# A change to a kernel

A Trainium2 kernel in raw Bass. Each change is traced through the code before it is run; then its result is given, and at the end why.

## The inputs

From the reference program:

~~~python
D_MODEL = 1024
BATCH = 1
SEQ = 512
DEPTH = 2
DEC_BATCH = 8
DEC_SEQ = 8
PAST_LEN = 256
PAGE_SIZE = 128
POOL_WIDTH = D_MODEL // 4
POOL_WINDOWS = (2, 4, 8, 16)
POOL_GROUP_W = POOL_WIDTH // len(POOL_WINDOWS)
POOL_KEEP = max(POOL_WINDOWS) - 1
GMLP_WIDTH = D_MODEL // 4
GMLP_GROUPS = 4
GMLP_GROUP_W = GMLP_WIDTH // GMLP_GROUPS
CHUNK = 128
N_HEADS = 8
HEAD_DIM = 64
N_KV_HEADS = 2
GQA = N_HEADS // N_KV_HEADS
NSA_WIDTH = N_HEADS * HEAD_DIM
ROT_DIM = HEAD_DIM // 4
ROPE_THETA = 500000.0
CMP_LEN = 32
CMP_STRIDE = 16
CMP_HIDDEN = 2 * HEAD_DIM
SEL_LEN = 64
SEL_TOPN = 16
WINDOW = 512
Q_BLOCK = 128
N_EXPERTS = 16
N_EXPERT_GROUPS = 4
EXPERTS_PER_GROUP = N_EXPERTS // N_EXPERT_GROUPS
TOP_K = 2
D_EXPERT = D_MODEL // 4
DN_ALPHA = (2 * DEPTH) ** 0.25
DN_BETA = (8 * DEPTH) ** -0.25
LN_EPS = 1e-5
NEG_INF = -1e30
FORCE = 1e9
IN_SPLITS = (POOL_WIDTH, GMLP_WIDTH, GMLP_WIDTH, NSA_WIDTH, 6 * N_KV_HEADS * HEAD_DIM, 3 * N_HEADS, 3 * D_MODEL)
~~~

## The kernel

This version passes the check below. Parts that the changes do not touch are left out, as marked.

~~~python
from contextlib import ExitStack
import numpy as np
import concourse.bass as bass
from concourse import mybir
F32 = mybir.dt.float32
F32R = mybir.dt.float32r
I32 = mybir.dt.int32
BF16 = mybir.dt.bfloat16
ALU = mybir.AluOpType
ACT = mybir.ActivationFunctionType
AX = mybir.AxisListType
D, SEQ, L = 1024, 512, 2
B, TS, PAST, PAGE = 8, 8, 256, 128
NS = B * TS
TOK = SEQ + NS
KT_D = D // 128
NT = SEQ // 128
TILES = [128] * NT + [NS]
NTT = len(TILES)
WIN = (2, 4, 8, 16)
KEEP = 15
HD, NH, NKV, GQA = 64, 8, 2, 4
CL, CS = 32, 16
HID = 128
E, EG, FE = 16, 4, 256
N_POOL = B * (PAST // PAGE) * 5 // 4
ALPHA = (2 * L) ** 0.25
EPS = 1e-5
NEG = -1e30
Q0, KV0, A0, V0, G0, TM = 0, 512, 1280, 1536, 1792, 1816
NCH = 4
CW = TM // NCH
# ... lines 33 to 38 left out
MAXCH = 24
SLOTS = MAXCH * 128
# ... lines 41 to 45 left out
               ("chunk", 32), ("gm", 128), ("gms", 64), ("blk", 4), ("rowhead", 4), ("mhalf", NTT), ("gsel", 256), ("lane", 128), ("row1", 1), ("tile128", 2 * NTT),
# ... lines 47 to 57 left out
def constants():
# ... lines 59 to 87 left out
    for w in WIN:
# ... lines 89 to 92 left out
        sb, sr = np.arange(B * KEEP) // KEEP, np.arange(B * KEEP) % KEEP - KEEP
# ... lines 94 to 107 left out
    put("chunk", np.tile(np.arange(32), (128, 1)))
# ... lines 109 to 111 left out
    put("rowhead", (r % 32 // 8)[:, None] == np.arange(4)[None])
    put("mhalf", np.full((128, NTT), -0.5))
    put("lane", np.tile(r, (128, 1)))
# ... lines 115 to 121 stand in the diff
    gs = np.zeros((64, 2, 128))
    for g in range(2):
        for p in range(128):
# ... lines 125 to 130 stand in the diff
    def after(self, ins):
# ... lines 132 to 154 stand in the diff
        k.x = sb("x", [128, NTT, D])
        k.xT, k.xT_low = two_types(nc, ctx, "xT", [128, KT_D, TOK])
        k.oT, k.oT_low = two_types(nc, ctx, "oT", [128, KT_D, TOK])
        k.pt = sb("page_ids", [1, B * PAST // PAGE], I32)
        k.mk = sb("mask16", [128, 6 * 128], BF16)
        k.rk = sb("count16", [128, 2, 128], BF16)
        k.wr = sb("w_router", [128, KT_D, E])
# ... lines 162 to 180 stand in the diff
                k.KT = sp("KT", [128, 2, SEQ])
                k.KTs = sp("KT_sample", [128, 2, NS])
# ... lines 183 to 189 left out
                k.s = {n: k.small[:, lo:hi] for n, (lo, hi) in _S.items()}
# ... lines 191 to 197 stand in the diff
            k.w_hi, k.w_lo = sem("gate_up_high"), sem("gate_up_low")
            merge(k)
            experts(k)
            nums = [s.num for s in k.sems]
# ... lines 202 to 223 stand in the diff
    pages_in, const_in, pages_sorted = sem("cmp_pages_in"), sem("constants_in"), sem("cmp_pages_sorted")
    pe_in = sem("cmp_pe_in")
    unit_done, z_done, z_out = sem("z_unit_done"), sem("z_done"), sem("z_out")
    z_cleared, x_restored = sem("z_cleared"), sem("xT_restored")
    roped, t_done, t_out = sem("roped"), sem("t_done"), sem("t_out")
# ... lines 229 to 233 left out
    d_done, d_out, mix_done, mix_out, y_done, y_out = (sem("pool_d_done"), sem("pool_d_out"), sem("mix_done"),
# ... lines 235 to 242 left out
                                           sem("cmp_prob_ready"))
# ... lines 244 to 263 stand in the diff
            spool = se("pool_state", [128, 256])
            pe_rows = se("pe_rows", [128, 2, CL // 2])
            pages = [k.qT[:, :, :].rearrange("p i s -> p (i s)").rearrange("p (h v t) -> p h v t", h=NKV, v=2),
                     se("cmp_pages_b", [128, NKV, 2, 512])[:, :, :, :]]
# ... lines 268 to 274 stand in the diff
            u1 = se("u1", [128, 4, UW])
        dT = k.oT[:, 0:2, :]
        spare = k.oT[:, 4:8, :].rearrange("p a t -> p (a t)")
        bx, bt, hid = (spare[:, n * 4 * NB:(n + 1) * 4 * NB].rearrange("p (n m) -> p n m", n=4) for n in range(3))
# ... lines 279 to 285 stand in the diff
            cp = sl("cmp_probs", [128, NT, NH, 32])
# ... lines 287 to 289 left out
        block = ctx.enter_context(nc.Block())
# ... lines 291 to 295 left out
        TH = TOK // 2
# ... lines 297 to 316 left out
        def columns(n):
            kind, t, i, br = units[n]
# ... lines 319 to 327 left out
        @block.sync
        def _(sp):
            for u in range(NU):
# ... lines 331 to 345 stand in the diff
            sp.dma_start(io["o_pool_s"][l, :, 0:KEEP - TS, :], io["state_pool"][l, :, TS:KEEP, :]).then_inc(k.stored, 16)
            sp.wait_ge(roped, 2)
            for n, (op, os) in enumerate([("o_cmp_p", "o_cmp_s"), ("o_sel_p", "o_sel_s"), ("o_win_p", None)]):
                cols = slice(KV0 + 256 * n, KV0 + 256 * (n + 1))
                sp.dma_start(io[op][l].rearrange("(i p) c -> p i c", p=128), k.z[:, 0:NT, cols]).then_inc(k.stored, 16)
                if os:
                    sp.dma_start(io[os][l], k.z[0:NS, NT, cols]).then_inc(k.stored, 16)
                else:
                    for b in range(B):
                        sp.dma_start(io["o_win_s"][l, b, PAST - TS:PAST, :],
                                       k.z[b * TS:(b + 1) * TS, NT, cols]).then_inc(k.stored, 16)
            sp.wait_ge(z_out, NRES)
            sp.dma_start(io["o_pool_p"][l], k.z[128 - KEEP:128, NT - 1, A0:A0 + 256]).then_inc(k.stored, 16)
            for b in range(B):
                sp.dma_start(io["o_pool_s"][l, b, KEEP - TS:KEEP, :],
                               k.z[b * TS:(b + 1) * TS, NT, A0:A0 + 256]).then_inc(k.stored, 16)
            sp.wait_ge(vn_ready, 1)
            sp.dma_start(io["o_gmlp_s"][l], vn[0:NS, NT, :]).then_inc(vn_stored, 16)
# ... lines 364 to 373 stand in the diff
            pool.memset(k.z[64:128, NT, :], 0.0).then_inc(z_cleared, 1)
            pool.wait_ge(z_cleared, 1)
# ... lines 376 to 381 stand in the diff
                pool.dma_start(pages[j // 8][:, :, :, at:at + PAGE // 2], io["cmp_pages"][l, page]).then_inc(pages_in, 16)
            pool.wait_ge(const_in, 16)
            for q in range(4):
                unit_ended(pool, NU - 4 + q)
                ks = slice(2 * q, 2 * q + 2)
                pool.tensor_tensor(k.xT[:, ks, :], k.xT_low[:, ks, :].bitcast(F32),
                                   xh[:, ks, :].bitcast(F32), ALU.add).then_inc(x_restored, 1)
            pool.wait_ge(stat_ready, 1)
            k.pool.after(pool.tensor_scalar(rs[:, :], mv[:, :, 1], EPS, None, ALU.add))
            pool.tensor_tensor(rs[:, :], rs[:, :], c["mhalf"], ALU.pow).then_inc(rstd_ready, 1)
        def project_tensor(pe):
# ... lines 393 to 396 left out
            for u in range(NU):
                chunk, q = u // 4, u % 4
# ... lines 399 to 657 left out
        @block.tensor
        def _(pe):
            project_tensor(pe)
# ... lines 661 to 675 stand in the diff
                    if n == "u":
                        dst, rows, cols = uT[:, r // 2, r % 2 * TH:(r % 2 + 1) * TH], 128, TH
                    else:
                        dst, rows, cols = k.z[0:TILES[r], r, n * CW:(n + 1) * CW], TILES[r], CW
                    act.copy(dst, ps[0:rows, res % 8, 0:cols]).then_inc(z_out, 1)
            def sort_pages(part):
                if part == 0:
                    act.wait_ge(pages_in, 16 * NPAGES)
                if part < 4:
# ... lines 685 to 687 left out
                    act.copy(dst, src).then_inc(pages_sorted, 1)
# ... lines 689 to 752 left out
            def copies(n):
                kind, t, i, br = units[n]
                if kind == "cs":
                    return
                for h in range(NKV):
                    act.wait_ge(pt_done, 2 * nth_t[n] + h + 1)
                    if kind == "cmp":
                        act.copy(PTc[:, h, :], ps[:, 4 + h, :]).then_inc(pt_out, 1)
                        continue
                    v = nth_value[n]
                    if v >= 2:
                        act.wait_ge(av_done, v - 1)
                    w = {"kv": (t + 1) * 128, "scmp": 128, "skv": 256}[kind]
                    last = act.copy(PT[:, v % 2, h, 0:w], ps[:, 4 + h, 0:w])
                    if kind == "skv":
                        last = act.copy(PT[0:NS, v % 2, h, 256:384], ps[0:NS, 4 + h, 256:384])
                    last.then_inc(pt_out, 1)
# ... lines 770 to 789 left out
        def _(act):
            project_scalar(act)
            mix_scalar(act)
            attend_scalar(act)
        def project_vector(dve):
            def rope(base, n, step):
# ... lines 796 to 804 left out
                dve.tensor_tensor(half(0), t[0], t[1], ALU.subtract)
                return dve.tensor_tensor(half(8), t[2], t[3], ALU.add)
            def rest(low, src, high):
# ... lines 808 to 814 stand in the diff
                rest(wl[:, u % RING, 0:width[u]], w32[:, u % RING, 0:width[u]],
                     wh[:, u % HRING, 0:width[u]]).then_inc(w_lo, 1)
# ... lines 817 to 1000 left out
        def _(dve):
            project_vector(dve)
            mix_vector(dve)
            attend_vector(dve)
STATIC = 14
RING_E = 3
PIECES = 4
PW = 4096 // PIECES
EARLY = 3
class Norm:
    def __init__(self, k, name, row, eps, ctx):
        self.k, self.eps = k, eps
        sem = k.sem
        self.summed, self.rstd_ready = sem(name + "_stats"), sem(name + "_rstd")
# ... lines 1015 to 1024 stand in the diff
        eng.dma_start(self.vec[:, :, :], src).then_inc(self.vec_in, 16)
    def half_stats(self, dve, i, h):
        k, rows = self.k, TILES[i]
        return dve.bn_stats(self.st[0:rows, i, h, :], k.x[0:rows, i, h * 512:(h + 1) * 512])
    def spread(self, dve, i):
        k, rows = self.k, TILES[i]
# ... lines 1031 to 1034 left out
        rows = TILES[i]
# ... lines 1036 to 1039 left out
        k, rows = self.k, TILES[i]
# ... lines 1041 to 1043 left out
        for cols in halves:
# ... lines 1045 to 1048 left out
        for h, cols in enumerate(halves):
# ... lines 1050 to 1053 left out
    def transposes(self, pe, i):
        k, rows = self.k, TILES[i]
        if i:
            pe.wait_ge(self.t_out, i)
        for kk in range(KT_D):
            if kk % 4 == 0:
                pe.wait_ge(self.ready, 2 * i + kk // 4 + 1)
            last = pe.transpose(k.ps[:, 6 + kk // 4, kk % 4 * 128:kk % 4 * 128 + rows],
                                k.x[0:rows, i, kk * 128:(kk + 1) * 128], k.ident[0:rows, 0:rows])
        last.then_inc(self.t_done, 1)
    def copies(self, act, i):
        k, rows = self.k, TILES[i]
        act.wait_ge(self.t_done, i + 1)
        for h in range(2):
            last = act.copy(k.xT[:, 4 * h:4 * h + 4, i * 128:i * 128 + rows],
                            k.ps[:, 6 + h, :].rearrange("p (a t) -> p a t", a=4)[:, :, 0:rows])
        last.then_inc(self.t_out, 1)
def merge(k):
    nc, io, l, ps = k.nc, k.io, k.layer, k.ps
    sem = k.sem
    RING, HRING = 4, 3
    HALF = D // 2
    w_in, wo_in = [sem(f"w_in{n}") for n in range(RING)], [sem(f"wo_in{n}") for n in range(4)]
    x_hi, x_lo, w_hi, w_lo = sem("x_high_ready"), sem("x_low_ready"), sem("w_high_ready"), sem("w_low_ready")
    m_hi, m_lo, wo_hi, wo_lo = sem("merged_high"), sem("merged_low"), sem("wo_high"), sem("wo_low")
# ... lines 1079 to 1087 stand in the diff
        tg = sb("tanh_gate", [128, 2, TOK])
        part = sb("branch_part", [128, TOK])
# ... lines 1090 to 1096 left out
        norm = Norm(k, "ln1", 0, 4 * EPS, ctx)
        block = ctx.enter_context(nc.Block())
        TILE_OF = ((0, 1), (2, 3), (4, 5, 6, 7))
        TH = TOK // 2
# ... lines 1101 to 1107 left out
        def _(sp):
            for u in range(NU):
                if u >= RING:
                    sp.wait_ge(unit_done, u - RING + 1)
                dst = w32[:, u % RING, 0:width[u]]
                if u < NG_:
                    sp.dma_start(dst, io["wm"][l, u // 3, :, UNIT_AT[u % 3]:UNIT_AT[u % 3 + 1]]).then_inc(w_in[u % RING], 16)
                else:
                    kk = 2 * (u - NG_)
                    sp.dma_start(dst.rearrange("p (k n) -> p k n", k=2), io["wo"][l, :, kk:kk + 2, 0:HALF]
                                 ).then_inc(w_in[u % RING], 16)
            sp.wait_ge(unit_done, NG_)
            for q in range(4):
                sp.dma_start(wo32[:, 2 * q:2 * q + 2, :], io["wo"][l, :, 2 * q:2 * q + 2, HALF:D]).then_inc(wo_in[q], 16)
            norm.load(sp)
            sp.wait_ge(unit_done, NU)
            for n in range(RING_E):
                sp.dma_start(k.gu[:, n, :], io["we"][l, n, :, 0:4096]).then_inc(k.gu_in[n], 16)
                if n < 2:
                    sp.dma_start(k.dw[:, n, :], io["we"][l, n, :, 4096:6144]).then_inc(k.dw_in[n], 16)
# ... lines 1128 to 1133 stand in the diff
                pe.matmul(out, w[0], x[0], start=first, stop=False)
                pe.matmul(out, w[0], x[1], start=False, stop=False)
# ... lines 1136 to 1138 left out
            for u in range(NG_):
# ... lines 1140 to 1150 left out
                ks = TILE_OF[b]
# ... lines 1152 to 1309 left out
        def _(pool):
            for i in range(NTT):
                norm.rstd(pool, i)
class Chunk:
    def __init__(self, n, slot, side, half, nth):
        self.n, self.slot, self.side, self.half, self.nth = n, slot, side, half, nth
def fixed_chunk(c):
    return Chunk(c, c % RING_E, c % 2, c // 2, c // RING_E + 1)
# ... lines 1318 to 1320 left out
def experts(k):
    nc, io, l, ps, c = k.nc, k.io, k.layer, k.ps, k.c
    sem = k.sem
    ex_ready, sel_ready, rank_done = sem("exp_ready"), sem("choice_ready"), sem("rank_done")
    plan_ready, ex_clear = sem("plan_ready"), sem("exp_cleared")
    lanes_ready, table_done, table_ready = sem("lanes_ready"), sem("slot_table_done"), sem("slot_table_ready")
    gu_in, dw_in, w_hi, w_lo = k.gu_in, k.dw_in, k.w_hi, k.w_lo
    gu, guL, guH, dw = k.gu, k.guL, k.guH, k.dw
    idx_ready, x_in = sem("idx_ready"), [sem("rows_in_a"), sem("rows_in_b")]
    xt_done, xt_hi, xt_lo = sem("rowsT_done"), sem("rowsT_high"), sem("rowsT_low")
    gu_done, tanh_ready, silu_ready, h_ready = sem("gate_up_done"), sem("gate_tanh_ready"), sem("silu_ready"), sem("hidden_ready")
    ht_done, ht_out, dn_done, y_out = sem("hiddenT_done"), sem("hiddenT_out"), sem("down_done"), sem("y_out")
# ... lines 1333 to 1349 stand in the diff
            idx = [sb("row_idx_a", [128, 1], I32), sb("row_idx_b", [128, 1], I32)]
            odx = [sb("out_idx_a", [128, 1], I32), sb("out_idx_b", [128, 1], I32)]
            xg = [sb("rows_a", [128, D]), sb("rows_b", [128, D])]
            xTH, xTL = sb("rowsT_high", [128, KT_D, 128], F32R), sb("rowsT_low", [128, KT_D, 128], F32R)
# ... lines 1354 to 1364 stand in the diff
                best2, sums = sr("pair_best", [128, NTT * EG, 2]), sr("pair_sums", [128, NTT * EG, 3])
                gs, gr = sr("group_score", [128, NTT, EG]), sr("group_rank", [128, NTT, EG])
# ... lines 1367 to 1369 left out
                nov, basev = sr("n_over", [128, E]), sr("base", [128, E])
                over4 = sr("over4", [128, E, 4])
# ... lines 1372 to 1377 stand in the diff
            block = ctx.enter_context(nc.Block())
            XB, GB, HB, YB = 0, 2, 4, 5
# ... lines 1380 to 1383 left out
            def _(sp):
                def load_gu(ch, e):
                    sp.dma_start(gu[:, ch.slot, :], io["we"][l, e, :, 0:4096]).then_inc(gu_in[ch.slot], 16)
                def load_dw(ch, e):
                    sp.dma_start(dw[:, ch.slot, :], io["we"][l, e, :, 4096:6144]).then_inc(dw_in[ch.slot], 16)
                load_dw(fixed_chunk(2), 2)
                norm.load(sp)
                for n in range(RING_E, STATIC + 1):
                    if n < STATIC:
                        sp.wait_ge(gu_done, n - RING_E + 1)
                        load_gu(fixed_chunk(n), n)
                    if n > RING_E:
                        sp.wait_ge(dn_done, n - RING_E)
                        load_dw(fixed_chunk(n - 1), n - 1)
                with sp.Fori(0, pairs(sp)) as p:
                    two = [looped_chunk(p, a) for a in range(2)]
                    e = [sp.value_load(plan[0:1, bass.ds(ch.n, 1)], min_val=0, max_val=E - 1) for ch in two]
                    for a in range(2):
                        sp.wait_ge(gu_done, two[a].n - 1)
                        load_gu(two[a], e[a])
                    for a in range(2):
                        sp.wait_ge(dn_done, two[a].n - 1)
                        load_dw(two[a], e[a])
            @block.tensor
            def _(pe):
# ... lines 1409 to 1416 left out
                for a in (1, 0):
# ... lines 1418 to 1429 stand in the diff
                                            xg[side][:, kk * 128:(kk + 1) * 128], k.ident)
                    last.then_inc(xt_done, 1)
                def next_rows_t(ch):
                    pe.wait_ge(x_in[1 - ch.side], (ch.half + ch.side + 1) * 16)
                    rows_t(1 - ch.side)
                def gate_up(ch):
                    out = ps[:, GB + ch.side, :]
                    for kk in range(KT_D):
# ... lines 1438 to 1441 left out
                        cols = slice(kk * 512, (kk + 1) * 512)
# ... lines 1443 to 1481 left out
            def _(act):
# ... lines 1483 to 1522 left out
                with act.Fori(0, pairs(act)) as p:
                    two = [looped_chunk(p, a) for a in range(2)]
# ... lines 1525 to 1533 left out
            def _(pool):
                for a in range(2):
                    pool.memset(xg[a][:, :], 0.0).then_inc(rows_cleared, 1)
                pool.wait_ge(k.x1_stored, 16 * NTT)
                pool.wait_ge(rows_cleared, 2)
                pool.wait_ge(table_ready, 1)
                def gather(side, at):
                    pool.indirect_dma_start(xg[side][:, :], None, io["x1"], bass.IndirectOffsetOnAxis(at, 0),
# ... lines 1542 to 1548 stand in the diff
                    pool.sem_clear(idx_ready)
# ... lines 1550 to 1571 stand in the diff
                step = k.dve.after
# ... lines 1573 to 1634 left out
                for a in (1, 0):
                    dve.tensor_tensor(R[:, a * NTT:(a + 1) * NTT, :],
                                      lane[:, a * NTT:(a + 1) * NTT].unsqueeze(2).broadcast_to([128, NTT, 128]),
                                      c["lane"].unsqueeze(1).broadcast_to([128, NTT, 128]), ALU.is_equal).then_inc(lanes_ready, 1)
# ... lines 1639 to 1643 left out
                dve.scalar_tensor_tensor(table[:, 0, :], t, -1.0, unused[:, 0, :], ALU.add, ALU.add).then_inc(table_ready, 1)
# ... lines 1645 to 1648 left out
                step(dve.reciprocal(v[:, 2, :], v[:, 2, :]))
# ... lines 1650 to 1658 stand in the diff
                    step(dve.tensor_tensor(big[0:1, :, :], cumx[0:1, 1:E + 1].unsqueeze(1).broadcast_to([1, 32, E]),
                                           pf[:, 0:32].unsqueeze(2).broadcast_to([1, 32, E]), ALU.is_le))
# ... lines 1661 to 1669 left out
                def rows_low(count):
                    for h in range(2):
# ... lines 1672 to 1689 stand in the diff
                    two = [looped_chunk(p, a) for a in range(2)]
                    gate_up_low(two[0])
# ... lines 1692 to 1701 stand in the diff
                for i in range(NTT):
                    norm.rstd(pool, i)
                n = pool.value_load(plan[0:1, 32:33], min_val=1, max_val=(MAXCH - STATIC) // 2)
                for a in range(2):
                    pool.wait_ge(x_in[a], n * 16 + 16 * (STATIC // 2 + 1))
# ... lines 1707 to 1744 stand in the diff
    c = np.ascontiguousarray
    out = {}
    xp, xs = a["x_prompt"].reshape(SEQ, D), a["x_sample"].reshape(NS, D)
# ... lines 1748 to 1763 left out
    for b, br in enumerate((a["w_branch_pool"].reshape(L, 2, 128, D), a["w_branch_gmlp"].reshape(L, 2, 128, D), heads)):
        br = br.reshape(L, -1, 128, KT_D, 128).transpose(0, 3, 2, 1, 4).reshape(L, KT_D, 128, -1)
# ... lines 1766 to 1808 left out
def kernel(**inputs):
# ... lines 1810 to 1813 left out
    io = {n: nc.dram_tensor("in_" + n, v.shape, mybir.dt.from_np(v.dtype), kind="ExternalInput").ap() for n, v in arrays.items()}
    for n, shape in _OUTS:
        io[n] = nc.dram_tensor("out_" + n, shape, F32, kind="ExternalOutput").ap()
    io["x1"] = nc.dram_tensor("x1_rows", (TOK, D), F32).ap()
    io["ys"] = nc.dram_tensor("expert_rows", (SLOTS, D), F32).ap()
# ... lines 1819 to 1827 left out
~~~

## The check

Each version is built for the chip and then run in the instruction-level simulator with its race detector on. The run must end, and the outputs must be finite and agree with the reference within bounds. A version can fail by a data race, a semaphore race, a deadlock, NaN or inf, wrong values, a read of memory that it has not written, or a refusal by the build. The simulator fills memory that was never written with NaN and refuses most reads of bytes that still belong to an earlier tile.

## Change 1, to the kernel above

~~~diff
--- before.py
+++ after.py
@@ -115,7 +115,7 @@
     put("row1", r + 1)
     put("tile128", np.tile(128 * (np.arange(2 * NTT) % NTT), (128, 1)))
     put("over", np.tile(128 * (15 - np.arange(16)), (128, 1)))
-    spare = np.concatenate([np.zeros(MAXCH + 2), 2 * TOK + np.arange(MAXCH + 2)])
+    spare = np.concatenate([np.zeros(MAXCH + 2), TOK + np.arange(MAXCH + 2)])
     put("pad", np.where(r[:, None] < 127, 8192, spare[None]) + 1)
     put("fix", np.tile(np.where(np.arange(32) < 16, np.arange(32), 0), (128, 1)))
     put("e128", np.tile(128 * np.arange(16), (128, 1)))
@@ -125,6 +125,7 @@
             gs[(4 * g + p // 32) * 8 + p % 8, g, p] = 1
     put("gsel", gs)
     return c
+RING_Z = 4
 class Steps:
     def __init__(self, eng, sem):
         self.eng, self.sem, self.n = eng, sem, 0
@@ -132,23 +133,29 @@
         self.n += 1
         ins.then_inc(self.sem, 1)
         self.eng.wait_ge(self.sem, self.n)
+LAYER_NAME = [""]
+def sbuf(nc, name, shape, dt):
+    return nc.sbuf_tensor(name + LAYER_NAME[0], shape, dt)
 def two_types(nc, ctx, name, shape):
-    with nc.sbuf_tensor(name + "_low", shape, F32R) as low:
+    with sbuf(nc, name + "_low", shape, F32R) as low:
         pass
-    return ctx.enter_context(nc.sbuf_tensor(name, shape, F32)), low
+    return ctx.enter_context(sbuf(nc, name, shape, F32)), low
 class Ctx:
     pass
 def build(nc, io):
     with ExitStack() as ctx:
         k = Ctx()
         k.nc, k.io = nc, io
+        LAYER_NAME[0] = ""
         def sb(name, shape, dt=F32):
-            return ctx.enter_context(nc.sbuf_tensor(name, shape, dt))
+            return ctx.enter_context(sbuf(nc, name, shape, dt))
         k.sems = []
+        k.by_name = {}
         def sem(name):
-            s = ctx.enter_context(nc.semaphore(name))
-            k.sems.append(s)
-            return s
+            if name not in k.by_name:
+                k.by_name[name] = ctx.enter_context(nc.semaphore(name))
+                k.sems.append(k.by_name[name])
+            return k.by_name[name]
         k.sem = sem
         k.const = sb("const", [128, NCONST])
         k.c = {n: k.const[:, lo:hi] for n, (lo, hi) in _C.items()}
@@ -162,19 +169,18 @@
         k.br = sb("b_router", [128, E])
         k.ps = ctx.enter_context(nc.psum_tensor("ps", [128, 8, 512], F32))
         k.ident = k.c["ident"]
-        first_in = sem("first_inputs_in")
-        k.x_in = sem("x_in")
+        k.pt_in, k.router_in, k.x_in = sem("page_ids_in"), sem("router_in"), sem("x_in")
+        k.x0_in = [sem(f"x0T_in{q}") for q in range(4)]
+        k.first_w = [sem(f"z_first_w_in{u}") for u in range(RING_Z)]
         k.sems.clear()
         dve_s, act_s, pool_s = sem("dve_step"), sem("act_step"), sem("pool_step")
-        k.dve, k.act, k.pool = Steps(nc.vector, dve_s), Steps(nc.scalar, act_s), Steps(nc.gpsimd, pool_s)
-        prologue(k, first_in)
-        nc.all_engine_barrier(sems_to_clear=range(pool_s.num, pool_s.num + 1))
-        k.pool.n = 0
-        with nc.Fori(0, L) as layer:
-            k.layer = layer
+        for l in range(L):
+            k.layer = l
+            LAYER_NAME[0] = f"_{l + 1}" if l else ""
+            k.dve, k.act, k.pool = Steps(nc.vector, dve_s), Steps(nc.scalar, act_s), Steps(nc.gpsimd, pool_s)
             with ExitStack() as phase:
                 def sp(name, shape, dt=F32):
-                    return phase.enter_context(nc.sbuf_tensor(name, shape, dt))
+                    return phase.enter_context(sbuf(nc, name, shape, dt))
                 k.z = sp("z", [128, NTT, TM])
                 k.qT = sp("qT", [128, GQA, SEQ])
                 k.qsT = sp("qsT", [128, B, GQA, TS])
@@ -191,7 +197,7 @@
                 front(k)
             with ExitStack() as weights:
                 k.gu, k.guL = two_types(nc, weights, "gate_up", [128, RING_E, 4096])
-                k.dw = weights.enter_context(nc.sbuf_tensor("down", [128, RING_E, 2048], F32))
+                k.dw = weights.enter_context(sbuf(nc, "down", [128, RING_E, 2048], F32))
             k.guH = [t[:, :, :].rearrange("p a t -> p (a t)")[:, 0:4096] for t in (k.oT_low, k.xT_low)]
             k.gu_in = [sem(f"gate_up_in{n}") for n in range(RING_E)]
             k.dw_in = [sem(f"down_in{n}") for n in range(RING_E)]
@@ -202,22 +208,13 @@
             assert sorted(nums) == list(range(min(nums), max(nums) + 1))
             nc.gpsimd.dma_reset(range(min(nums), max(nums) + 1))
             nc.all_engine_barrier(sems_to_clear=range(min(nums), max(nums) + 1))
-def prologue(k, first_in):
-    nc, io = k.nc, k.io
-    with nc.Block() as block:
-        @block.sync
-        def _(sp):
-            sp.dma_start(k.pt[:, :], io["page_table"]).then_inc(first_in, 16)
-            sp.dma_start(k.xT[:, :, :], io["x0T"]).then_inc(first_in, 16)
-            sp.dma_start(k.wr[:, :, :], io["w_router"].rearrange("(k p) e -> p k e", p=128)).then_inc(first_in, 16)
-            sp.dma_start(k.br[:, :], io["br"]).then_inc(first_in, 16)
-            sp.dma_start(k.x[:, 0:NT, :], io["xp"].rearrange("(i p) d -> p i d", p=128)).then_inc(k.x_in, 16)
-            sp.dma_start(k.x[0:NS, NT, :], io["xs"]).then_inc(k.x_in, 16)
-            sp.wait_ge(first_in, 16 * 4)
+def first_weights(k, sp, l, u):
+    sp.dma_start(k.z_ring[:, u, :].rearrange("p (k n) -> p k n", k=2), k.io["wtm"][l, 0, :, 2 * u:2 * u + 2, :]
+                 ).then_inc(k.first_w[u], 16)
 def front(k):
     nc, io, l, ps, c = k.nc, k.io, k.layer, k.ps, k.c
     sem = k.sem
-    RING, HRING = 4, 3
+    RING, HRING = RING_Z, 3
     NPAGES = B * PAST // PAGE
     w_in, small_in = [sem(f"z_w_in{n}") for n in range(RING)], sem("small_in")
     x_hi, x_lo, w_hi, w_lo = sem("z_x_high"), sem("z_x_low"), sem("z_w_high"), sem("z_w_low")
@@ -244,20 +241,20 @@
     pt_done, pt_out, av_done = sem("pt_done"), sem("pt_out"), sem("av_done")
     o_done, o_out = sem("o_done"), sem("o_out")
     with ExitStack() as ctx:
-        st = ctx.enter_context(nc.sbuf_tensor("v_stats", [128, NTT, 6], F32))
-        mv = ctx.enter_context(nc.sbuf_tensor("v_mv", [128, NTT, 2], F32))
-        rs = ctx.enter_context(nc.sbuf_tensor("v_rstd", [128, NTT], F32))
-        bias = ctx.enter_context(nc.sbuf_tensor("cmp_bias", [128, 4], F32))
-        gt = ctx.enter_context(nc.sbuf_tensor("gate_tmp", [128, 2, NKV, 3, 4], F32))
-        mx = ctx.enter_context(nc.sbuf_tensor("row_max", [128, 3, NKV], F32))
-        den = ctx.enter_context(nc.sbuf_tensor("den", [128, 3, NKV], F32))
-        rden = ctx.enter_context(nc.sbuf_tensor("den_inverse", [128, 3, NKV], F32))
-        mxc = ctx.enter_context(nc.sbuf_tensor("cmp_max", [128, NT, NH], F32))
-        wc = ctx.enter_context(nc.sbuf_tensor("cmp_weight", [128, NT, NH], F32))
+        st = ctx.enter_context(sbuf(nc, "v_stats", [128, NTT, 6], F32))
+        mv = ctx.enter_context(sbuf(nc, "v_mv", [128, NTT, 2], F32))
+        rs = ctx.enter_context(sbuf(nc, "v_rstd", [128, NTT], F32))
+        bias = ctx.enter_context(sbuf(nc, "cmp_bias", [128, 4], F32))
+        gt = ctx.enter_context(sbuf(nc, "gate_tmp", [128, 2, NKV, 3, 4], F32))
+        mx = ctx.enter_context(sbuf(nc, "row_max", [128, 3, NKV], F32))
+        den = ctx.enter_context(sbuf(nc, "den", [128, 3, NKV], F32))
+        rden = ctx.enter_context(sbuf(nc, "den_inverse", [128, 3, NKV], F32))
+        mxc = ctx.enter_context(sbuf(nc, "cmp_max", [128, NT, NH], F32))
+        wc = ctx.enter_context(sbuf(nc, "cmp_weight", [128, NT, NH], F32))
         xh = k.oT_low
         with ExitStack() as early:
             def se(name, shape, dt=F32):
-                return early.enter_context(nc.sbuf_tensor(name, shape, dt))
+                return early.enter_context(sbuf(nc, name, shape, dt))
             XT = se("XT", [128, 2, CS // 2, NKV, UW])
             uT = se("uT", [128, 2, TOK])
             vn = se("vn", [128, NTT, 256])
@@ -268,7 +265,8 @@
             rt = vn[:, :, :].rearrange("p i c -> p (i c)").rearrange("p (a c) -> p a c", a=4)
             with ExitStack() as rings:
                 w32, wl = two_types(nc, rings, "z_w_ring", [128, RING, 2 * CW])
-                wh = rings.enter_context(nc.sbuf_tensor("z_w_high_part", [128, HRING, 2 * CW], F32R))
+                k.z_ring = w32
+                wh = rings.enter_context(sbuf(nc, "z_w_high_part", [128, HRING, 2 * CW], F32R))
             w1 = se("w1", [128, 2, CS, HID])
             wmT = se("wmT", [128, 4, 128])
             wmsT = se("wmsT", [128, 4, NS])
@@ -279,7 +277,7 @@
         hrep = spare[:, 12 * NB:12 * NB + NKV * 4 * 32].rearrange("p (h i c) -> p h i c", h=NKV, i=4)
         with ExitStack() as late:
             def sl(name, shape, dt=F32):
-                return late.enter_context(nc.sbuf_tensor(name, shape, dt))
+                return late.enter_context(sbuf(nc, name, shape, dt))
             P = sl("probs", [128, 3, NKV, 512])
             PT = sl("probsT", [128, 2, NKV, 512])
             PTc = sl("cmp_probsT", [128, NKV, 512])
@@ -331,15 +329,29 @@
                 n, kk = CHUNKS[u // 4], 2 * (u % 4)
                 if u >= RING:
                     unit_ended(sp, u - RING)
+                if u < RING:
+                    if l == 0:
+                        ks = slice(2 * u, 2 * u + 2)
+                        sp.dma_start(k.xT[:, ks, :], io["x0T"][:, ks, :]).then_inc(k.x0_in[u], 16)
+                        first_weights(k, sp, 0, u)
+                    if l == 0 and u == RING - 1:
+                        sp.dma_start(k.pt[:, :], io["page_table"]).then_inc(k.pt_in, 16)
+                    continue
                 src = io["wu"][l, :, kk:kk + 2, :] if n == "u" else io["wtm"][l, n, :, kk:kk + 2, :]
                 sp.dma_start(w32[:, u % RING, 0:width[u]].rearrange("p (k n) -> p k n", k=2), src
                              ).then_inc(w_in[u % RING], 16)
                 if u == RING:
                     sp.dma_start(k.const[:, :], io["consts"]).then_inc(const_in, 16)
                 if u == RING + 2:
+                    if l == 0:
+                        sp.dma_start(k.wr[:, :, :], io["w_router"].rearrange("(k p) e -> p k e", p=128)).then_inc(k.router_in, 16)
+                        sp.dma_start(k.br[:, :], io["br"]).then_inc(k.router_in, 16)
                     sp.dma_start(pe_rows[:, :, :], io["peT"][l]).then_inc(pe_in, 16)
                     sp.dma_start(k.small[:, :], io["small"][l]).then_inc(small_in, 16)
                     sp.dma_start(spool[0:B * KEEP, :], io["state_pool2"][l]).then_inc(small_in, 16)
+            if l == 0:
+                sp.dma_start(k.x[:, 0:NT, :], io["xp"].rearrange("(i p) d -> p i d", p=128)).then_inc(k.x_in, 16)
+                sp.dma_start(k.x[0:NS, NT, :], io["xs"]).then_inc(k.x_in, 16)
             sp.wait_ge(z_done, NRES)
             sp.dma_start(w1[:, :, :, :], io["w1"][l]).then_inc(w1_in, 16)
             sp.dma_start(io["o_win_s"][l, :, 0:PAST - TS, :], io["state_win"][l, :, TS:PAST, :]).then_inc(k.stored, 16)
@@ -364,10 +376,12 @@
             sp.wait_ge(u_done, 2)
             sp.wait_ge(x_ready, 2)
             sp.wait_ge(vn_stored, 16)
+            sp.wait_ge(k.pt_in, 16)
             for j in range(NPAGES):
                 page = sp.value_load(k.pt[0:1, j:j + 1], min_val=0, max_val=N_POOL - 1)
                 sp.dma_start(sel[:, j // 2, j % 2, :], io["sel_pages"][l, page]).then_inc(sel_in, 16)
             sp.dma_start(win[:, :, :, :], io["win_rows"][l]).then_inc(win_in, 16)
+            sp.wait_ge(k.router_in, 32)
             sp.wait_ge(k.stored, 16 * k.n_stored)
         @block.gpsimd
         def _(pool):
@@ -376,6 +390,7 @@
             for h in range(NKV):
                 k.pool.after(pool.memset(k.kcT[(1 - h) * HD:(2 - h) * HD, h, :], 0.0))
             unit_ended(pool, 0)
+            pool.wait_ge(k.pt_in, 16)
             for j in range(NPAGES):
                 page = pool.value_load(k.pt[0:1, j:j + 1], min_val=0, max_val=N_POOL - 1)
                 at = j % 8 * PAGE // 2
@@ -661,15 +676,22 @@
             mix_tensor(pe)
             attend_tensor(pe)
         def project_scalar(act):
-            act.wait_ge(z_cleared, 1)
             def x_high(q):
+                if l > 0:
+                    return
+                act.wait_ge(k.x0_in[q], 16)
                 act.copy(xh[:, 2 * q:2 * q + 2, :], k.xT[:, 2 * q:2 * q + 2, :]).then_inc(x_hi, 1)
             def w_high(u):
-                act.wait_ge(w_in[u % RING], 16 * (u // RING + 1))
+                if u < RING:
+                    act.wait_ge(k.first_w[u], 16 * (l + 1))
+                else:
+                    act.wait_ge(w_in[u % RING], 16 * (u // RING))
                 if u >= HRING:
                     unit_ended(act, u - HRING)
                 act.copy(wh[:, u % HRING, 0:width[u]], w32[:, u % RING, 0:width[u]]).then_inc(w_hi, 1)
             def results(chunk):
+                if chunk == 0:
+                    act.wait_ge(z_cleared, 1)
                 for r in range(BANKS[chunk]):
                     res, n = FIRST[chunk] + r, CHUNKS[chunk]
                     act.wait_ge(z_done, res + 1)
@@ -808,7 +830,8 @@
                 return dve.tensor_tensor(low, src, high.bitcast(F32), ALU.subtract)
             def x_low(q):
                 ks = slice(2 * q, 2 * q + 2)
-                dve.wait_ge(x_hi, q + 1)
+                if l == 0:
+                    dve.wait_ge(x_hi, q + 1)
                 rest(k.xT_low[:, ks, :], k.xT[:, ks, :], xh[:, ks, :]).then_inc(x_lo, 1)
             def w_low(u):
                 dve.wait_ge(w_hi, u + 1)
@@ -1015,10 +1038,10 @@
         self.centred, self.ready = sem(name + "_centred"), sem(name + "_ready")
         self.t_done, self.t_out, self.vec_in = sem(name + "_t_done"), sem(name + "_t_out"), sem(name + "_vec_in")
         nc = k.nc
-        self.vec = ctx.enter_context(nc.sbuf_tensor(name + "_gb", [128, 2, D], F32))
-        self.st = ctx.enter_context(nc.sbuf_tensor(name + "_st", [128, NTT, 2, 6], F32))
-        self.mv = ctx.enter_context(nc.sbuf_tensor(name + "_mv", [128, NTT, 2], F32))
-        self.rs = ctx.enter_context(nc.sbuf_tensor(name + "_rs", [128, NTT], F32))
+        self.vec = ctx.enter_context(sbuf(nc, name + "_gb", [128, 2, D], F32))
+        self.st = ctx.enter_context(sbuf(nc, name + "_st", [128, NTT, 2, 6], F32))
+        self.mv = ctx.enter_context(sbuf(nc, name + "_mv", [128, NTT, 2], F32))
+        self.rs = ctx.enter_context(sbuf(nc, name + "_rs", [128, NTT], F32))
         self.row = row
     def load(self, eng):
         src = self.k.io["ln"][self.k.layer, self.row:self.row + 2, :].unsqueeze(0).broadcast_to([128, 2, D])
@@ -1079,9 +1102,10 @@
     unit_done, g_ready, b_out, merged = sem("unit_done"), sem("gate_ready"), sem("branch_out"), sem("merged")
     m_done, m_out, x1_stored = sem("mix_product_done"), sem("mix_product_out"), sem("x1_stored")
     k.x1_stored, k.lg_done = x1_stored, sem("logits_done")
+    k.sum_started = sem("sum_rows_started")
     with ExitStack() as ctx:
         def sb(name, shape, dt=F32):
-            return ctx.enter_context(nc.sbuf_tensor(name, shape, dt))
+            return ctx.enter_context(sbuf(nc, name, shape, dt))
         w32, wl = two_types(nc, ctx, "w_ring", [128, RING, 1536])
         wh = sb("w_high", [128, HRING, 1536], F32R)
         xh = sb("xT_high", [128, KT_D, TOK], F32R)
@@ -1128,6 +1152,7 @@
             for i, rows in enumerate(TILES):
                 sp.wait_ge(norm.ready, 2 * i + 2)
                 sp.dma_start(io["x1"][i * 128:i * 128 + rows, :], k.x[0:rows, i, :]).then_inc(x1_stored, 16)
+                sp.dma_start(io["ys"][i * 128:i * 128 + rows, :], k.x[0:rows, i, :]).then_inc(k.sum_started, 16)
         @block.tensor
         def _(pe):
             def product(out, w, x, first, last):
@@ -1333,17 +1358,17 @@
     y_stored = [sem("y_stored_a"), sem("y_stored_b")]
     rows_cleared = sem("rows_cleared")
     x_stored = sem("layer_output_stored")
-    yg_in, y_added = [sem(f"y_rows_in{i}") for i in range(NTT)], sem("y_rows_added")
+    xs_in = [sem(f"sum_rows_in{i}") for i in range(NTT)]
+    split_ready, wslot_done, wcol_ready = sem("weights_split"), sem("slot_weights_done"), sem("chunk_weight_ready")
     with ExitStack() as outer:
         def so(name, shape, dt=F32):
-            return outer.enter_context(nc.sbuf_tensor(name, shape, dt))
+            return outer.enter_context(sbuf(nc, name, shape, dt))
         so("expert_weights", [128, RING_E, 6144])
         norm = Norm(k, "ln2", 2, EPS / ALPHA ** 2, outer)
-        wt = so("pair_weight", [128, 2, NTT])
         plan = so("plan", [1, 34], I32)
         with ExitStack() as ctx:
             def sb(name, shape, dt=F32):
-                return ctx.enter_context(nc.sbuf_tensor(name, shape, dt))
+                return ctx.enter_context(sbuf(nc, name, shape, dt))
             S3 = [128, NTT, E]
             NTAB = MAXCH + 2
             table = sb("slot_table", [128, 2, NTAB], I32)
@@ -1354,11 +1379,12 @@
             tgt = [sb("gtanh_a", [128, FE]), sb("gtanh_b", [128, FE])]
             h1 = [sb("hid_a", [128, FE]), sb("hid_b", [128, FE])]
             hT = sb("hidT", [128, 2, 128])
+            wslot, wcol = sb("slot_weight", [128, NTAB]), sb("chunk_weight", [128, 2])
             cum, cumx = sb("cum", [1, 1]), sb("cum_before", [128, E + 1])
             big, pf = sb("cmpbuf", [1, 32, E]), sb("plan_f", [1, 34])
             with ExitStack() as routing:
                 def sr(name, shape, dt=F32):
-                    return routing.enter_context(nc.sbuf_tensor(name, shape, dt))
+                    return routing.enter_context(sbuf(nc, name, shape, dt))
                 ex, aff, score, t1, place = sr("ex", S3), sr("aff", S3), sr("score", S3), sr("rt1", S3), sr("place", S3)
                 oh, pick = sr("onehot", [128, 2, NTT, E]), sr("pick", [128, 2, NTT, E])
                 both = sr("both", S3, BF16)
@@ -1372,6 +1398,9 @@
                 slotf = sr("slot_f", [128, 2, NTT])
                 sloti, lane, chunkno = (sr(n, [128, 2 * NTT], I32) for n in ("slot_i", "slot_lane_i", "slot_chunk_i"))
                 C3 = sr("slot_rows", [128, 2 * NTT, 3, NTAB], BF16)
+                CW3 = sr("slot_weights", [128, 2 * NTT, 3, NTAB], BF16)
+                wt, rest = sr("pair_weight", [128, 2, NTT]), sr("weight_rest", [128, 2, NTT])
+                w16 = sr("weight16", [128, 3, 2, NTT], BF16)
                 R = sr("slot_lane", [128, 2 * NTT, 128], BF16)
                 unused = sr("slot_unused", [128, 2, NTAB])
             y = [sb("y_a", [128, D]), sb("y_b", [128, D])]
@@ -1418,12 +1447,18 @@
                     pe.wait_ge(lanes_ready, 2 - a)
                     for i, rows in enumerate(TILES):
                         n = a * NTT + i
-                        pe.matmul(ps[:, 6, 0:NTAB], R[0:rows, n, :], C3[0:rows, n, 0, :],
-                                  start=(a == 1 and i == 0), stop=False, skip_group_check=True)
-                        last = pe.matmul(ps[:, 6, 0:(1 + a) * NTAB], R[0:rows, n, :],
-                                         C3[0:rows, n, 1:2 + a, :].rearrange("p w c -> p (w c)"),
-                                         start=False, stop=(a == 0 and i == NTT - 1), skip_group_check=True)
+                        for w in range(2):
+                            last = pe.matmul(ps[:, 6, 0:NTAB], R[0:rows, n, :], C3[0:rows, n, w, :],
+                                             start=(a == 1 and i == 0 and w == 0), stop=(a == 0 and i == NTT - 1 and w == 1),
+                                             skip_group_check=True)
                 last.then_inc(table_done, 1)
+                pe.wait_ge(split_ready, 1)
+                for n in range(2 * NTT):
+                    rows = TILES[n % NTT]
+                    for w in range(3):
+                        last = pe.matmul(ps[:, 7, 0:NTAB], R[0:rows, n, :], CW3[0:rows, n, w, :], start=(n == 0 and w == 0),
+                                         stop=(n == 2 * NTT - 1 and w == 2), skip_group_check=True)
+                last.then_inc(wslot_done, 1)
                 def rows_t(side):
                     for kk in range(KT_D):
                         last = pe.transpose(ps[:, XB + kk // 4, kk % 4 * 128:(kk % 4 + 1) * 128],
@@ -1542,7 +1577,8 @@
                                             bounds_check=TOK - 1, oob_is_err=False).then_inc(x_in[side], 16)
                 def scatter(side, at):
                     pool.indirect_dma_start(io["ys"], bass.IndirectOffsetOnAxis(at, 0), y[side][:, :], None,
-                                            bounds_check=2 * TOK + NTAB, oob_is_err=False).then_inc(y_stored[side], 16)
+                                            bounds_check=TOK + NTAB, oob_is_err=False, compute_op=ALU.add
+                                            ).then_inc(y_stored[side], 16)
                 def looked_up(dst, which, at):
                     pool.tensor_copy(dst[:, :], table[:, which, bass.ds(at, 1)]).then_inc(idx_ready, 1)
                     pool.wait_ge(idx_ready, 1)
@@ -1550,22 +1586,26 @@
                     return dst[:, 0:1]
                 for n in range(2):
                     gather(n, table[:, 0, n:n + 1])
+                for n in range(2):
+                    pool.wait_ge(xt_done, n + 1)
+                    gather(n, table[:, 0, n + 2:n + 3])
+                pool.wait_ge(table_ready, 2)
+                pool.wait_ge(k.sum_started, 16 * NTT)
                 for n in range(STATIC):
-                    pool.wait_ge(xt_done, n + 1)
-                    gather(n % 2, table[:, 0, n + 2:n + 3])
-                    if n == 1:
-                        pool.wait_ge(table_ready, 2)
+                    if n + 4 < STATIC + 2:
+                        pool.wait_ge(xt_done, n + 3)
+                        gather(n % 2, table[:, 0, n + 4:n + 5])
+                    pool.wait_ge(y_out, n + 1)
                     if n:
-                        pool.wait_ge(y_out, n)
-                        scatter((n - 1) % 2, table[:, 1, n - 1:n])
-                pool.wait_ge(y_out, STATIC)
-                scatter((STATIC - 1) % 2, table[:, 1, STATIC - 1:STATIC])
+                        pool.wait_ge(y_stored[(n - 1) % 2], 16 * ((n + 1) // 2))
+                    scatter(n % 2, table[:, 1, n:n + 1])
                 with pool.Fori(0, pairs(pool)) as p:
                     for a in range(2):
                         ch = looped_chunk(p, a)
                         pool.wait_ge(xt_done, ch.n + 1)
                         gather(a, looked_up(idx[a], 0, p * 2 + (STATIC + a + 2)))
                         pool.wait_ge(y_out, ch.n + 1)
+                        pool.wait_ge(y_stored[1 - a], p * 16 + 16 * (STATIC // 2 + a))
                         scatter(a, looked_up(odx[a], 1, p * 2 + (STATIC + a)))
             @block.vector
             def _(dve):
@@ -1650,9 +1690,16 @@
                 step(dve.tensor_scalar(v[:, 2, :], v[:, 2, :], 0.5 / ALPHA, None, ALU.mult))
                 step(dve.tensor_tensor(wt[:, :, :], v[:, 0:2, :], v[:, 2, :].unsqueeze(1).broadcast_to([128, 2, NTT]), ALU.mult))
                 step(dve.scalar_tensor_tensor(unused[:, 1, :], t, 0.0, pads[:, 1, :], ALU.is_equal, ALU.mult))
-                step(dve.scalar_tensor_tensor(unused[:, 1, :], t, -1.0, unused[:, 1, :], ALU.add, ALU.add))
-                dve.scalar_tensor_tensor(table[:, 1, :], ps[:, 6, NTAB:2 * NTAB], float(TOK), unused[:, 1, :], ALU.mult, ALU.add
-                                         ).then_inc(table_ready, 1)
+                dve.scalar_tensor_tensor(table[:, 1, :], t, -1.0, unused[:, 1, :], ALU.add, ALU.add).then_inc(table_ready, 1)
+                for w in range(3):
+                    step(dve.tensor_copy(w16[:, w, :, :], (wt if w == 0 else rest)[:, :, :]))
+                    if w < 2:
+                        step(dve.tensor_tensor(rest[:, :, :], (wt if w == 0 else rest)[:, :, :], w16[:, w, :, :], ALU.subtract))
+                for w in range(3):
+                    last = dve.tensor_tensor(CW3[:, :, w, :], C3[:, :, 2, :],
+                                             w16[:, w, :, :].rearrange("p a i -> p (a i)").unsqueeze(2).broadcast_to([128, n2, NTAB]),
+                                             ALU.mult)
+                last.then_inc(split_ready, 1)
                 def plan_chunks():
                     chunk = c["chunk"][0:1, :]
                     step(dve.tensor_scalar(pf[:, 0:32], chunk, 16.0, None, ALU.subtract))
@@ -1672,18 +1719,21 @@
                         dve.wait_ge(xt_hi, count * 2 - 1 + h)
                         dve.tensor_tensor(xTL[:, 4 * h:4 * h + 4, :], ps[:, XB + h, :].rearrange("p (a t) -> p a t", a=4),
                                           xTH[:, 4 * h:4 * h + 4, :].bitcast(F32), ALU.subtract).then_inc(xt_lo, 1)
-                def hidden(ch):
+                def hidden(ch, weight):
                     tg = tgt[ch.side][:, :]
                     dve.wait_ge(tanh_ready, ch.n + 1)
                     dve.scalar_tensor_tensor(tg, tg, 1.0, ps[:, GB + ch.side, 0:FE], ALU.add, ALU.mult).then_inc(silu_ready, 1)
                     dve.wait_ge(silu_ready, ch.n + 1)
-                    dve.tensor_tensor(h1[ch.side][:, :], tg, ps[:, GB + ch.side, FE:2 * FE], ALU.mult).then_inc(h_ready, 1)
+                    dve.scalar_tensor_tensor(h1[ch.side][:, :], tg, weight, ps[:, GB + ch.side, FE:2 * FE], ALU.mult, ALU.mult
+                                             ).then_inc(h_ready, 1)
                 rows_low(1)
+                dve.wait_ge(wslot_done, 1)
+                step(dve.tensor_copy(wslot[:, :], ps[:, 7, 0:NTAB]))
                 for n in range(STATIC):
                     if n + 1 < STATIC:
                         gate_up_low(fixed_chunk(n + 1))
                     rows_low(n + 2)
-                    hidden(fixed_chunk(n))
+                    hidden(fixed_chunk(n), wslot[:, n:n + 1])
                     if n == 1:
                         plan_chunks()
                 with dve.Fori(0, pairs(dve)) as p:
@@ -1692,10 +1742,11 @@
                     for a in range(2):
                         if a == 0:
                             gate_up_low(two[1])
-                        hidden(two[a])
+                        dve.tensor_copy(wcol[:, a:a + 1], wslot[:, bass.ds(p * 2 + (STATIC + a), 1)]).then_inc(wcol_ready, 1)
+                        dve.wait_ge(wcol_ready, p * 2 + (a + 1))
+                        hidden(two[a], wcol[:, a:a + 1])
                         rows_low(two[a].n + 2)
         with ExitStack() as ctx:
-            yg = ctx.enter_context(nc.sbuf_tensor("y_rows", [128, NTT, 2, D], F32))
             block = ctx.enter_context(nc.Block())
             @block.gpsimd
             def _(pool):
@@ -1707,38 +1758,41 @@
                 pool.wait_ge(k.stored, 16 * k.n_stored)
             @block.vector
             def _(dve):
-                for i, rows in enumerate(TILES):
-                    x = k.x[0:rows, i, :]
-                    dve.wait_ge(yg_in[i], 16)
-                    for a in range(2):
-                        dve.scalar_tensor_tensor(x, yg[0:rows, i, a, :], wt[0:rows, a, i:i + 1], x,
-                                                 ALU.mult, ALU.add).then_inc(y_added, 1)
-                        dve.wait_ge(y_added, 2 * i + a + 1)
+                for i in range(NTT):
+                    dve.wait_ge(xs_in[i], 16)
                     norm.half_stats(dve, i, 0)
                     k.dve.after(norm.half_stats(dve, i, 1))
                     norm.spread(dve, i)
                     norm.normalise(dve, i)
             @block.tensor
             def _(pe):
-                for i in range(NTT):
-                    norm.transposes(pe, i)
+                if l < L - 1:
+                    for i in range(NTT):
+                        norm.transposes(pe, i)
             @block.scalar
             def _(act):
-                for i in range(NTT):
-                    norm.copies(act, i)
+                if l < L - 1:
+                    for i, rows in enumerate(TILES):
+                        norm.copies(act, i)
+                        act.wait_ge(norm.t_out, i + 1)
+                        cols = slice(i * 128, i * 128 + rows)
+                        act.copy(k.oT_low[:, :, cols], k.xT[:, :, cols])
             @block.sync
             def _(sp):
                 n = sp.value_load(plan[0:1, 32:33], min_val=1, max_val=(MAXCH - STATIC) // 2)
                 for a in range(2):
                     sp.wait_ge(y_stored[a], n * 16 + 16 * (STATIC // 2))
-                pairs_of = io["ys"][0:2 * TOK, :].rearrange("(a t) d -> t a d", a=2)
                 for i, rows in enumerate(TILES):
-                    sp.dma_start(yg[0:rows, i, :, :], pairs_of[i * 128:i * 128 + rows, :, :]).then_inc(yg_in[i], 16)
-                for i, rows in enumerate(TILES):
-                    sp.wait_ge(norm.ready, 2 * i + 2)
-                    out = io["y_p"][i * 128:(i + 1) * 128, :] if i < NT else io["y_s"]
-                    sp.dma_start(out, k.x[0:rows, i, :]).then_inc(x_stored, 16)
-                sp.wait_ge(x_stored, 16 * NTT)
+                    sp.dma_start(k.x[0:rows, i, :], io["ys"][i * 128:i * 128 + rows, :]).then_inc(xs_in[i], 16)
+                if l < L - 1:
+                    for u in range(RING_Z):
+                        first_weights(k, sp, l + 1, u)
+                else:
+                    for i, rows in enumerate(TILES):
+                        sp.wait_ge(norm.ready, 2 * i + 2)
+                        out = io["y_p"][i * 128:(i + 1) * 128, :] if i < NT else io["y_s"]
+                        sp.dma_start(out, k.x[0:rows, i, :]).then_inc(x_stored, 16)
+                    sp.wait_ge(x_stored, 16 * NTT)
                 sp.wait_ge(k.stored, 16 * k.n_stored)
 def layouts(inp):
     a = {n: np.asarray(v) for n, v in inp.items()}
~~~

### Trace

1. Hunks in order.
 - `spare`: pad destinations move from `2 * TOK` to `TOK`.
 - `RING_Z`, `sbuf`, `LAYER_NAME`: layers unroll in Python and tensors take a layer suffix. `sem` is cached by name.
 - New uncleared semaphores: `pt_in`, `router_in`, `x0_in[4]`, `first_w[4]`.
 - The prologue is removed and its loads move into `front`. The z ring's first four units come by `first_weights`.
 - `z_cleared` is waited for later, and `x_high` is skipped for `l > 0`.
 - Merge copies `k.x` to `ys` (`sum_started`).
 - Experts: the slot table drops its TOK digit, and bank 7 holds slot weights (`CW3`, `w16`, `wslot`, `wcol`). Scatter becomes an add, and gathers run further ahead.
 - The tail loads `k.x` from `ys`, copies `xT` to `oT_low`, and prefetches layer 1 weights.

2. Semaphores over two layers. `k.sems.clear()` follows creation of the load semaphores, so they lie outside the cleared range. In layer 1, `sem` returns the cached object without appending, so the contiguity assertion sees the same list. `Steps` restarts at 0 after the clear. `first_w[u]` reaches 16 in layer 0 and 32 in layer 1; the wait is `16 * (l + 1)`. For u=4 the wait is `w_in[0] >= 16*(4//4) = 16`, its first increment now that u=0 no longer uses it. For u=8 it is 32, the second. The counts close.

3. Does every removed prologue wait have a replacement? Page ids: both engines wait `k.pt_in` for 16 before `value_load`. Router: sp waits 32 for two DMAs at the end of `front`. `x0T`: ACT waits `x0_in[q]`, and DVE follows through `x_hi`. `k.x` was not waited for in the prologue either; its `x_in` consumer is in omitted lines and still sees 32.

4. Layer 1 skips the `x_hi` increments. DVE makes its wait only under `l == 0`. `xh` is `k.oT_low`, filled in the tail: ACT waits `norm.t_out` for i+1, then copies that tile's columns. Tiles of 128 ×4 + 64 cover all 576. The layer barrier orders this before layer 1. PE's wait on x parts is in omitted lines, so whether it names `x_hi` is not decidable here.

5. Does the prefetch into `k.z_ring` hit a live tail buffer? Tail buffers start at the phase base: 73728 (`expert_weights`) + 8192 (`vec`) + 240 + 40 + 20 + 136 = 82356 bytes. Below the ring in `front` stand z 36320, qT 8192, qsT 1024, KT 4096, KTs 512, uT 4608, vn 5120, spool 1024, pe_rows 128, pages 8192: 69216 bytes. `XT` adds 128·UW, and omitted tensors add more. UW is not printed; sixteen-token strides of 512 prompt plus 2048 past tokens suggest about 160, hence 20480 bytes, giving 89696. No overlap on that estimate. Layer 1 allocates in the same order, so its ring has the same address.

6. `first_weights` indexes `wtm[l, 0]`, while the old source used `CHUNKS[0]`. `CHUNKS` is omitted, so equality with 0 cannot be confirmed.

7. Slot table. Each slot sums digits w=0 and 1 for both a; t is token+1. Table 1 becomes t−1, or pad−1 where t=0. Lane 127 gives TOK+c, at most 576+25=601, under the bound 602; lanes below 127 give 8192 and are dropped. Bank 6 starts once, at a=1, i=0, w=0.

8. Slot weights. `wt` splits into three bf16 parts, with `step` after each copy and subtraction; `rest` is written before it is read. CW3 needs `C3[:, :, 2, :]` for all ten n; its writer is omitted. PE waits `split_ready`, then writes bank 7 with one start. Expert outputs use banks 0 to 6 (`XB..YB`), and DVE reads bank 7 after `wslot_done`. The start of `CW3` lies under `y`, but `y` needs a down product issued later on PE, and the Trainium skill states that matmuls complete in program order. DVE's `rows_low(1)` depends on PE passing `split_ready`, already incremented; no cycle.

9. `hidden` now has one SBUF tensor, a [128,1] fp32 SBUF scalar and one PSUM tensor; the Trainium skill allows one PSUM tensor input on VectorE. Loop: `wcol[:, a]` is waited at p·2+a+1, matching one increment per chunk. The top column is 23 of 26.

10. Gathers. Two, then two after `xt_done` 1 and 2, then n=0..11 fetch columns 4..15: sixteen, as before. Gather n+4 reuses side n%2 after `xt_done >= n+3`, so chunk n+2 was consumed. Is there a cycle with scatter n? The wait needs PE in chunk n+1. Evacuating y for chunk n needs scatter n−2 and for n+1 needs scatter n−1, both issued in earlier trips. No cycle.

11. Scatter adds. The Trainium skill warns that accumulates read the destination and write later, so overlaps lose updates. n=1 waits `y_stored[0] >= 16`; n=2 waits `y_stored[1] >= 16`; n=13 waits `y_stored[0] >= 112`, seven scatters. Loop p=0: side 1 at 112, then side 0 at 128. All adds are serial. Within a chunk one expert sees each token once, so indices are distinct. The base copy is closed by `pool.wait_ge(k.sum_started, 16 * NTT)`.

12. Is every accumulated row initialised? `sum_started` fills rows 0..575 only. Lane 127 of an unfilled chunk adds into row 576+c, which no printed line writes in layer 0. That destination therefore starts as NaN fill. Its slot weight is zero, so 0 is added and the row stays NaN. Do these rows reach a result? The tail reads `ys[i*128 : i*128+rows]`, ending at 575. The NaN stays in discarded rows; failure requires the simulator to reject the accumulate's own destination read. This is a real exposure, not closed by a line.

13. Tail. sp waits both `y_stored` totals before loading `k.x`; DVE waits each `xs_in`. The old addition and its weights are now in `ys`, with 0.5/ALPHA carried by `wt`. Layer 1 skips transposes and their copies together, so no wait is orphaned. Layer 1's refill of `ys` follows layer 0's `xs_in` waits.

14. Forecast. Counts, serialisation and buffer reuse close on the printed lines. The riskiest new access is the accumulating scatter: its useful rows close by `sum_started` and the alternating `y_stored` waits. The spare rows hold NaN but no output reads them. A rejected spare-row read would be the first failure; second come the omitted `x_hi`, `CHUNKS` and `C3` lines. A narrow pass is expected.

Verdict before the run: it passes the check (chance of passing: 56 in 100).

### Result

The version read memory that it had not written, or went out of bounds.

~~~text
RuntimeError: Attempt to read data for sbuf tensor z_w_ring_2 (id: 162) accessed memory that's potentially conflicting with
  - z_w_ring (line 142, 
~~~

## Trying a fix

The message, cut after `(line 142,`, says that a read through `z_w_ring_2` met bytes that still belong to `z_w_ring`. In layer 0 `k.z_ring = w32` keeps the tensor named `z_w_ring`, and the tail's `first_weights(k, sp, l + 1, u)` fills units 0 to 3 through it. Layer 1 then makes a second tensor at the same place, since `sbuf` adds the suffix `_2`, and `w_high` reads units 0 to 3 through that one, for which no DMA was issued. The semaphore counts hold; the tensor differs. The suffix line sets it off. A repair that keeps the prefetch has to let layer 1 read through the tensor that the prefetch wrote. Layer 1's tensor does not exist yet at the prefetch, so keeping layer 0's is simplest. `x`, `xT` and `oT_low` are made once, so they escape the slip.

~~~diff
--- before.py
+++ after.py
@@ -266,5 +266,7 @@
             with ExitStack() as rings:
                 w32, wl = two_types(nc, rings, "z_w_ring", [128, RING, 2 * CW])
-                k.z_ring = w32
+                if l == 0:
+                    k.z_ring = w32
+                w32 = k.z_ring
                 wh = rings.enter_context(sbuf(nc, "z_w_high_part", [128, HRING, 2 * CW], F32R))
             w1 = se("w1", [128, 2, CS, HID])
~~~

Both layers now fill and read the ring through `z_w_ring`, while `two_types` still reserves the same bytes in layer 1, so the space total and the place of `wh` stay. The low-part tensor is written before it is read in each layer. The risk is a second fault in layer 1: a left-out PE wait on `x_hi`, which is no longer incremented there, or a late gather under the ring. A pass is more likely than not. Chance of passing: 70 in 100.

The patched version passed the check.

The run confirms that nothing the check can see is left, so the feared `x_hi` wait and late gather did not stop it; the forecast guessed at left-out lines there. It was not run on a chip. The patch changes only which tensor layer 1 names: with equal addresses the program moves the same bytes in the same order, so it quiets the check. The prefetch stays whole, and nothing is given up. The suffix line, which the try blames, only names the second tensor; the second call of `two_types`, in the unrolled layer 1, makes it.

## Why change 1 failed

The deciding rule comes from the check's terms: most reads must go through the tensor that owns the bytes, the copy in `w_high` among them. Before the change, one `nc.Fori` body served both layers and filled all units of the ring itself, so writer and reader shared one tensor.

On a chip the bytes look right: the outer tensors are allocated once, each layer repeats the same phase allocations, and `first_w` is waited to `16 * (l + 1)`. So only the checker appears to object.

The trace in hindsight. Step 5 stood on the place and stopped short: "Layer 1 allocates in the same order, so its ring has the same address." It took an equal address as enough and otherwise tested only overlap with tail buffers. It did not ask under which tensor the prefetched bytes were written. Three printed places would have shown it: `LAYER_NAME[0] = f"_{l + 1}" if l else ""`, the `two_types` call inside each layer's `front`, and `first_weights` writing `k.z_ring` before layer 1 makes its own ring.

Step 2 closed the same hand-over by its semaphore counts, which are right but say nothing of ownership. Step 14's claim that "buffer reuse close on the printed lines" rested on step 5 and was false under this check, and the verdict fell with it. Step 5's sums, 82356 and 69216, recount correctly; its UW of about 160 was a guess.

Step 12's fear about the spare rows of `ys`, ranked first in step 14, was not what stopped the run. The patched version keeps those lines unchanged, so the check accepts them; that settles nothing beyond the check.

To carry over. When a loop over layers is unrolled and one layer prefetches for the next, check that the prefetch writes through the same tensor handle that the next layer reads. Under this check an equal address and a correct semaphore count do not suffice.
